# A change to a kernel

A Trainium2 kernel in raw Bass. Each change is traced through the code before it is run; then its result is given, and at the end why.

## The inputs

From the reference program:

~~~python
D_MODEL = 1024
BATCH = 1
SEQ = 256
DEPTH = 2
MIX_WIDTH = D_MODEL
GDN_HEADS = 4
GDN_HEAD_DIM = 128
GDN_WIDTH = GDN_HEADS * GDN_HEAD_DIM
GDN_CONV = 4
GDN_CHUNK = 64
NSA_HEADS = 8
NSA_KV_HEADS = 2
NSA_HEAD_DIM = 64
NSA_WIDTH = NSA_HEADS * NSA_HEAD_DIM
NSA_KV_WIDTH = NSA_KV_HEADS * NSA_HEAD_DIM
CMP_LEN = 32
CMP_STRIDE = 16
CMP_HIDDEN = 2 * NSA_HEAD_DIM
SEL_BLOCK = 64
N_SELECT = 16
WINDOW = 512
Q_BLOCK = 128
ROPE_THETA = 500000.0
ROT_DIM = NSA_HEAD_DIM // 4
D_FF = 2816
N_ADA = 9
NORM_EPS = 1e-6
IN_SIZES = (3 * GDN_WIDTH, GDN_WIDTH, GDN_HEADS, GDN_HEADS,
            NSA_WIDTH, NSA_KV_WIDTH, NSA_KV_WIDTH, NSA_KV_WIDTH,
            NSA_KV_WIDTH, NSA_KV_WIDTH, NSA_KV_WIDTH, 3 * NSA_HEADS)
IN_WIDTH = sum(IN_SIZES)
N_MIXERS = 2
N_META = 16
BLOCK = 128
EPS = 1e-6
NEG_INF = -1e30
FOX_HEADS = 16
FOX_HEAD_DIM = D_MODEL // FOX_HEADS
FOX_IN = 3 * D_MODEL + FOX_HEADS
FOX_FORGET_BIAS = 2.0
HG_HEADS = 8
HG_KEY_DIM = 128
N_GROUPS = 4
TOP_K = 2
def setup_inputs(seed=0):
    out = dict(first_inputs(seed))
    for name, value in second_inputs(seed + 1).items():
        if name != "x":
            out[name + "_2"] = value
    return out
def setup_inputs(seed=0):
    import zlib
    import numpy as np
    out = dict(_drawn_inputs(seed))
    spreads = {}
    factors = {'norm_g': 2.789,
     'gdn_norm_g': 5.031,
     'cmp_pe_k': 4.696,
     'nsa_norm_g': 4.081,
     'fox_norm_2': 3.613,
     'fox_b_f_2': 2.75,
     'fox_q_norm_2': 4.021,
     'fox_k_norm_2': 7.068,
     'hg_norm_2': 3.996,
     'hg_b_f_2': 64.0,
     'hg_lb_logits_2': 2.976,
     'hg_o_norm_2': 14.468,
     'moe_b_grp_2': 23.765,
     'moe_b_rt_2': 16.221,
     'moe_norm_2': 6.003}
    for name, (base, spread) in spreads.items():
        noise = np.random.default_rng([zlib.crc32(name.encode()), seed]).standard_normal(out[name].shape)
        drawn = base * np.exp(spread * noise) if base else spread * noise
        out[name] = jnp.asarray(drawn.astype(out[name].dtype))
    for name, factor in factors.items():
        out[name] = (out[name] * factor).astype(out[name].dtype)
    return out
~~~

## The kernel

This version passes the check below. Parts that the changes do not touch are left out, as marked.

~~~python
from contextlib import ExitStack
import numpy as np
import concourse.bass as bass
from concourse import mybir
P = 128
D = 1024
KC = D // P
T1 = 256
META = 16
T2 = T1 + META
DEPTH = 2
NADA = 9 * D // P
# ... lines 13 to 15 left out
NE = 32
W = 64
SLOTS = 2 * T2
# ... lines 19 to 24 left out
RING = 8
COLS = 256
SLAB = KC * COLS
NEG = -1e30
KT2 = ((0, META), (META, P), (META + P, P))
# ... lines 30 to 39 left out
    at, out = 0, {}
# ... lines 41 to 44 left out
CONST, NCONST = layout([("ident", P), ("ones", P), ("upper", P), ("negrow", T2), ("strict", P), ("blk64", P),
# ... lines 46 to 63 left out
    for at, layer, first in (((0, 0), 0, ADA_PART), ((0, 1), 1, 0), ((1, 0), 1, FFN_SHARE)):
# ... lines 65 to 75 left out
def slab_plan(stages):
    out = []
    for st in stages:
        if st[0] == "ada":
            out += [("ada", st[1], s, "pe") for s in range(st[2], st[3])]
        elif st[0] == "ffn":
            out += [("gate", st[1], st[2], 0, "pe"), ("up", st[1], st[2], 0, "pe")]
            for s in range(FFN_STEPS):
# ... lines 84 to 86 left out
                layer, lo, hi = ada_share(st[1], st[2], s)
# ... lines 88 to 120 left out
def arrivals(plan):
    count, out = [0] * RING, []
    for i in range(len(plan)):
        slot = i % RING - (1 if i and paired(plan, i - 1) else 0)
# ... lines 125 to 217 left out
def slab_array(s, a):
    k = s[0]
    part = lambda w, i, at=0: rows(w[:, at + i * COLS:at + (i + 1) * COLS], KC)
# ... lines 221 to 320 left out
        assert key not in seen, key
# ... lines 322 to 324 left out
def build(nc, ap, stages, marks):
    plan = slab_plan(stages)
    free, arrive = releases(plan), arrivals(plan)
    with ExitStack() as ctx:
        sb = lambda name, shape, dt=F32: ctx.enter_context(nc.sbuf_tensor(name, shape, dt))
        sem = lambda name: ctx.enter_context(nc.semaphore(name))
        def twice(name, shape):
            with nc.sbuf_tensor(name, shape, F32) as plain:
# ... lines 333 to 349 left out
        ps = ctx.enter_context(nc.psum_tensor("ps", [P, 8, 512], F32))
        col = lambda name, i=0, n=1: vec[:, VEC[name][0] + i:VEC[name][0] + i + n]
        cst = lambda name, i=0, n=P: const[:, CONST[name][0] + i:CONST[name][0] + i + n]
        ident, ones, upper = cst("ident"), cst("ones"), cst("upper")
        eps = cst("eps", 0, 1)
        def view(at, *shape, whole=arena):
            n = int(np.prod(shape))
            v = whole[:, at:at + n]
            if len(shape) == 1:
                return v
            names = "abcd"[:len(shape)]
            return v.rearrange(f"p ({' '.join(names)}) -> p {' '.join(names)}", **dict(zip(names, shape)))
# ... lines 362 to 371 left out
        slot_loaded = [sem(f"slot{i}_loaded") for i in range(RING)]
        def slab_here(eng, i):
            slot, value = arrive[i]
            eng.wait_ge(slot_loaded[slot], value)
# ... lines 376 to 409 left out
        def stepper(engine, l=None, path="sparse"):
            eng = {"pe": nc.tensor, "act": nc.scalar, "dve": nc.vector}[engine]
            name = (lambda e: e + "_step") if l is None else (lambda e: f"{path}_{e}{l}")
            def mark(ins, *key):
                marks.put(name(engine), key)
                ins.then_inc(s[name(engine)], 1)
            def await_(other, *key):
                eng.wait_ge(s[name(other)], marks.value(name(other), key))
# ... lines 418 to 420 left out
        bank = lambda i, n=512: ps[:, i, 0:n]
        xs = lambda n: x[:, :, T2 - n:T2]
        QI, QO, ZS, NQK, VC, KC2, VT, SMALL = 0, 3108, 6180, 7204, 8996, 9252, 10276, 10788
        UU, PPP, LO = 0, 1024, 2048
        KCMP, HC, VCMP, CB = SMALL + 264, 11108, 11168, 11296
        VB, KBE, KD, DECT, LL, QE, TT, OT, NW, STATE, VN = (11300, 12324, 13348, 14372, 15396, 16420, 17444, 18468,
# ... lines 427 to 449 left out
        before = lambda q, e: sum(j[4] == e for j in jobs[:job_at[q]])
# ... lines 451 to 489 left out
        RT, GT, GTT, GSEL, GBC = 0, 480, 576, 848, 1392
        MM, OH, POS, PRD, STARTS, CNT, INTS = 1936, 2032, 2224, 2320, 2512, 2544, 2580
        XE, PM, PRQ, ROWS, HTOK, XS, SILE, HTE, HIDE, YSB, GE, GTMP = (2620, 3644, 5276, 5470, 6560, 9632, 14496, 15008,
# ... lines 493 to 497 left out
        POSQ, SLOT, SLQ, GATE = GBC, RT + 392, RT + 398, RT + 404
# ... lines 499 to 508 left out
        part = lambda at, *shape: view(at, *shape, whole=arena_parts)
# ... lines 510 to 544 left out
        def _(pe):
# ... lines 546 to 548 left out
            def slab_in(i):
                slot, at = arrive[i]
                pe.wait_ge(slot_loaded[slot], at if trip[0] is None else trip[0] * (24 // RING * 16) + at)
# ... lines 552 to 596 left out
            def gdn(q, l):
# ... lines 598 to 629 left out
                tri, uu, pp, lo = view(TT, 8, P), view(UU, 8, P), view(PPP, 8, P), view(LO, 8, P)
                for lev in range(LEVELS):
                    for t in range(2):
                        await_("dve", q, "lo", lev, t)
# ... lines 634 to 705 left out
            def nsa_rope(q, l):
                nqk = view(NQK, 7, T1)
                for j in range(7):
                    mm = nc.tensor.matmul(ps[:, 4 + j // 2, j % 2 * T1:j % 2 * T1 + T1], cst("rope"), nqk[:, j],
# ... lines 710 to 721 left out
            def attention(q, st):
# ... lines 723 to 742 left out
                def turn(n):
# ... lines 744 to 749 left out
                    for e in range(2):
                        for c, (k0, kn, _) in enumerate(vv[e]):
# ... lines 752 to 754 left out
                def values(n):
# ... lines 756 to 763 left out
                    for e in range(2):
                        for c, (k0, kn, v) in enumerate(vv[e]):
# ... lines 766 to 777 left out
            def turn_outputs(q, st):
                for i, (at, qn) in enumerate(KT1):
# ... lines 780 to 788 left out
            def fox_sum(q, d):
                await_("act", q, "fsq", d)
                fox_bank7(q, f"s{d}")
                mark(nc.tensor.matmul(bank(7, T2), cst("blk64"), sq[:, d % 8, :], start=True, stop=True), q, "fss", d)
            def fox_turn(q, c):
                await_("dve", q, "o", c // 2 * 6 + 5)
                fox_bank7(q, f"t{c}")
                for i, (at, qn) in enumerate(KT2):
# ... lines 797 to 799 left out
            def fox_logits(q):
                for t, (at, size) in enumerate(KT2):
# ... lines 802 to 805 left out
            def fox_forget(q):
                lf = view(LF, 3, FOXH)
                await_("dve", q, "lf", 2)
                for t, (at, size) in enumerate(KT2):
                    for u in range(t + 1):
                        un = KT2[u][1]
# ... lines 812 to 814 left out
                for t, (at, size) in enumerate(KT2):
                    for u in range(t + 1):
                        un = KT2[u][1]
# ... lines 818 to 820 left out
            def hg_scan(q, st, slab, job):
                sc, kd, kdt, stt = view(HSC, 8, P), view(HKD, 8, P), view(HKDT, 8, P), view(HST, 8, P)
                qeb, hv = view(HQE, 8, P), view(HV, 3, D)
                hq, hk = view(HQ, KC, T2), view(HK, KC, T2)
                for t, (at, n) in enumerate(KT2):
# ... lines 826 to 891 left out
            def token_rows(q, g):
                half, t = divmod(g, 3)
                at, size = KT2[t]
                if g == 5:
                    await_("dve", q, "lg")
                for i in range(4):
                    mm = nc.tensor.transpose(ps[0:size, g, i * P:(i + 1) * P], h[:, 4 * half + i, at:at + size], ident)
                mark(mm, q, "htok", g)
            def sort_tokens(q, l):
                m3 = view(MM, 3, NE)
                await_("dve", q, "m")
                for u in range(3):
                    un = KT2[u][1]
                    mm = nc.tensor.matmul(ps[:, 7, 0:NE], ones[0:un], m3[0:un, u], start=(u == 0), stop=(u == 2))
                mark(mm, q, "count")
                for t in range(3):
                    for u in range(t + 1):
                        un = KT2[u][1]
                        mm = nc.tensor.matmul(ps[:, 6, NE * t:NE * t + NE], (upper if u == t else ones)[0:un], m3[0:un, u],
                                              start=(u == 0), stop=(u == t))
# ... lines 912 to 923 stand in the diff
                        for w, rows_of in enumerate((hi, lo)):
                            mm = nc.tensor.matmul(bank(banks[k % 4], T2), rows_of[0:size, t, k * P:(k + 1) * P],
                                                  pm[0:size, t, half * T2:(half + 1) * T2], start=(t == 0 and w == 0),
                                                  stop=(t == 2 and w == 1))
                    mark_at(mm, q, "xs", half, k)
            def slot_rows(q):
                await_("dve", q, "gates")
                for t, (at, size) in enumerate(KT2):
                    for v, c in enumerate((SLQ, SLQ + 1, GATE, GATE + 1)):
# ... lines 933 to 936 left out
            def sparse_pe(q, l, slab):
                mark2, await2 = stepper("pe", l)
                xe, hte, hide = view(XE, 2, KC, W), view(HTE, 2, 2 * P), view(HIDE, 2, 2, P)
                ysb, ge = view(YSB, 2, 512), view(GE, 2, T2)
                def up_part(e, k):
                    if k == 0:
                        await2("act", "xe", e)
                        if e >= 2:
                            await2("dve", "hte", e - 2)
                    for hh in range(2):
                        slab_here(pe, slab + up_at(e, k, hh))
                    for c in range(4):
                        for hh in range(2):
                            wt = slab_view(slab + up_at(e, k, hh), 4)
                            mm = nc.tensor.matmul(ps[W * hh:W * hh + W, e % 2, :], xe[:, e % 2, 4 * k + c], wt[:, c],
                                                  start=(k == 0 and c == 0), stop=(k == 1 and c == 3))
                    mm.then_inc(s["xu"], 1)
                def turn(e):
                    await2("dve", "hte", e)
                    if e:
                        await2("dve", "hide", e - 1)
                    for j in range(2):
                        mm = nc.tensor.transpose(ps[:, 2, j * P:(j + 1) * P], hte[:, e % 2, j * P:(j + 1) * P], ident)
                    mark2(mm, "turn", e)
                def down_part(e):
                    await2("dve", "hide", e)
                    if e:
                        await2("act", "ysb", e - 1)
                    for hh in range(2):
                        slab_here(pe, slab + down_at(e, hh))
                        wt = slab_view(slab + down_at(e, hh), 2)
                        for j in range(2):
                            for dh in range(2):
                                mm = nc.tensor.matmul(ps[W * dh:W * dh + W, 3, :], hide[:, e % 2, j, W * hh:W * hh + W],
# ... lines 971 to 973 left out
                def combine(e):
                    if e == 0:
                        for k in range(4, KC):
                            await2("act", q, "xs", 1, k)
                    await2("act", "ysb", e)
                    await2("dve", "ge", e)
                    for i in range(4):
                        n = 8 * e + 2 * i
                        if n >= 4:
                            pe.wait_ge(s["moe_x"], MOE_ADDS * l + 2 * (n - 2))
                        for dh in range(2):
                            rows64 = slice(W * dh, W * dh + W)
# ... lines 986 to 993 stand in the diff
                        up_part(e + 1, 0)
# ... lines 995 to 1005 stand in the diff
            def route(q, l, h_at):
                wr = col("wr", l * KC * 36, KC * 36).rearrange("p (k n) -> p k n", k=KC)
                for k in range(KC):
# ... lines 1009 to 1013 left out
                for t, at in enumerate((0, META, META + P)):
# ... lines 1015 to 1019 left out
            def dense_pe(q, l, slab):
                steps = 2 * NE
                mark2, await2 = stepper("pe", l, "dense")
                def up(k):
                    ex, hh = divmod(k, 2)
# ... lines 1025 to 1042 left out
                def down(k):
                    ex, hh = divmod(k, 2)
# ... lines 1045 to 1061 left out
                def step(k):
                    if k + 1 < steps:
                        if (k + 1) % 2 == 0:
# ... lines 1065 to 1072 stand in the diff
                mark2(mm, "gt")
                spread_gates(0)
                up(0)
# ... lines 1076 to 1081 left out
                    trip[0] = None
                for k in range(steps - 8, steps):
                    step(k)
# ... lines 1085 to 1091 stand in the diff
                    dense_pe(q, l, slab)
                with pe.Else():
                    sparse_pe(q, l, slab)
# ... lines 1095 to 1118 left out
            def ada_cols(n, j):
                pe.wait_ge(s["ada_acc"], n + 1)
                pick = cst("sel", 0, 1) if n < ADA_PART else ones[:, 0:1]
# ... lines 1122 to 1125 left out
            def mix_cols(q, st, lo, hi):
                for j in range(lo, hi):
                    ada_cols(ada_before(q) + j, j)
            def share_cols(st, step, n, m):
                _, lo, hi = ada_share(st[1], st[2], step)
                if hi > lo:
                    pe.wait_ge(s["ada_col"], m)
                    for j in range(hi - lo):
                        ada_cols(n + j, j)
                return n + hi - lo, m + (hi > lo)
# ... lines 1136 to 1139 left out
            def up_split(t, i, n, first=False, h_at=None):
                for f in range(2):
# ... lines 1142 to 1144 left out
                    for j in range(2):
                        if f == 0:
                            pe.wait_ge(s["w_lo"], split_at[i + j] + 1)
                        hi, lo = hi_slab(i + j), low_view(i + j)
                        cols = slice(f * P, (f + 1) * P)
                        for k in range(KC):
                            if h_at is not None and f == 0 and j == 0:
                                pe.wait_ge(s["h_lo"], h_at + k + 1)
                            mm = thirds(ps[:, u % 3, j * T1:j * T1 + n], hi[:, k, cols], lo[:, k, cols], hh_hi[:, k],
                                        hh_lo[:, k], k == 0, k == KC - 1)
                    mm.then_inc(s["up_done"], 1)
            def down_split(q, t, i, n, a):
                hi, lo = hi_slab(i, 2), low_view(i, 2)
                pe.wait_ge(s["hid_done"], 2 * t + 2)
                pe.wait_ge(s["w_lo"], split_at[i] + 1)
                for d in range(KC):
                    cols = slice(d * P, (d + 1) * P)
                    for f in range(2):
                        mm = thirds(ps[:, 3 + d // 2, d % 2 * T1:d % 2 * T1 + n], hi[:, f, cols], lo[:, f, cols],
# ... lines 1164 to 1170 left out
            for q, st in enumerate(stages):
# ... lines 1172 to 1191 left out
                if st[0] == "ffn":
# ... lines 1193 to 1195 left out
                    for a in range(FFN_STEPS):
# ... lines 1197 to 1203 left out
                        _, lo, hi = ada_share(st[1], st[2], a)
                        slab += 1 + hi - lo
# ... lines 1206 to 1281 left out
        def _(act):
# ... lines 1283 to 1290 left out
            def split_hi(i):
# ... lines 1292 to 1296 left out
                nc.scalar.copy(hi_slab(i), slab_view(i)).then_inc(s["w_hi"], 1)
# ... lines 1298 to 1300 left out
            def gdn(q, l):
# ... lines 1302 to 1340 left out
                for lev in range(LEVELS):
                    for t in range(2):
# ... lines 1343 to 1345 left out
                        mark(nc.scalar.copy(pp[:, 4 * t:4 * t + 4], ps[:, t, :].rearrange("p (a n) -> p a n", a=4)),
# ... lines 1347 to 1356 left out
                mark(nc.scalar.copy(vn[:, 0:4], four(2)), q, "vn", 0)
                await_("pe", q, "state")
                mark(nc.scalar.copy(st1, four(4)), q, "state")
                await_("pe", q, "o", 0)
                mark(nc.scalar.copy(ot[:, :, 0:P], four(5)), q, "ot", 0)
                await_("pe", q, "vn", 1)
                mark(nc.scalar.copy(vn[:, 4:8], four(3)), q, "vn", 1)
                await_("pe", q, "o", 1)
                mark(nc.scalar.copy(ot[:, :, P:T1], four(6)), q, "ot", 1)
# ... lines 1366 to 1373 left out
            def nsa_blocks(q, l, job):
# ... lines 1375 to 1377 left out
                for c, src in enumerate((nqk[:, 4], view(VC, T1))):
                    for g in range(2):
                        nc.scalar.copy(kc2[0:64, c, g, :], src[64 * g:64 * g + 64, :])
                        ins = nc.scalar.copy(kc2[64:128, c, g, 0:T1 - 1], src[64 * g:64 * g + 64, 1:T1])
                mark(ins, q, "kc2")
            def attention(q, st):
# ... lines 1384 to 1397 left out
                def copy(n):
                    br, i, j = units[n]
                    _, _, vv, tiles, keys = attn_operands(st, br, i, j)
                    qn = tiles[i][1]
                    await_("pe", q, "turn", n)
                    if n >= 2:
                        await_("pe", q, "pv", n - 2)
                    for e in range(2):
                        c = 0
                        if vv[e][0][1] < P:
                            kn = vv[e][0][1]
                            ins = nc.scalar.copy(pt[0:kn, n % 2, e, 0:qn], turn_bank(st, e, 0, qn)[0:kn])
                            c = 1
                        if c < len(vv[e]):
                            m = len(vv[e])
                            ins = nc.scalar.copy(pt[:, n % 2, e, c * P:m * P], turn_bank(st, e, c * P, m * P))
                    mark(ins, q, "pt", n)
                return exp, copy
# ... lines 1416 to 1422 left out
            def take_outputs(q, st):
                for i, (at, qn) in enumerate(KT1):
# ... lines 1425 to 1438 left out
            def value_in(q, job, i):
                idx = stage_jobs(("fox",))[i][1]
                act.wait_ge(s["proj_done"], job + i + 1)
                size = KT2[idx[1]][1]
                nc.scalar.copy(view(FV, 3, D)[0:size, idx[1], idx[0] * COLS:(idx[0] + 1) * COLS],
                               ps[0:size, (job + i) % 2, 0:COLS]).then_inc(s["proj_act"], 1)
            def fox_forget(q):
                a, b = view(LF + 48, 3, FOXH), view(LF + 96, 3, FOXH)
                for t, (at, size) in enumerate(KT2):
                    await_("dve", q, "fabs", t)
                    mark(nc.scalar.activation(b[0:size, t], b[0:size, t], ACT.Exp), q, "fe", t)
                for t, (at, size) in enumerate(KT2):
# ... lines 1451 to 1455 left out
            def fox_output(q, c):
                await_("pe", q, "y_att", c)
                mark(nc.scalar.copy(view(FY, KC, T2)[:, c], bank(7, T2)), q, "y_att", c)
            def hg_act(q, job, st):
# ... lines 1460 to 1463 left out
                def take(i):
# ... lines 1465 to 1471 left out
                    elif kind == "hv":
                        size = KT2[idx[1]][1]
                        ins = nc.scalar.copy(view(HV, 3, D)[0:size, idx[1], idx[0] * COLS:(idx[0] + 1) * COLS],
                                             ps[0:size, (job + i) % 2, 0:COLS])
                    else:
                        ins = nc.scalar.copy(hgt[:, idx], src)
# ... lines 1478 to 1480 left out
                nc.scalar.preload_act_table_set("natural_log_exp_and_others")
# ... lines 1482 to 1486 left out
                for t, (at, n) in enumerate(KT2):
# ... lines 1488 to 1504 left out
                    for k, i in enumerate(range(*hg_jobs[t])):
# ... lines 1506 to 1508 left out
                    if t:
                        await_("pe", q, "hs", t, 5)
                        for c in (0, 64):
                            nc.scalar.copy(sc[c:c + 32, :, c + 32:c + 64],
                                           ps[c:c + 32, 2, 0:256].rearrange("p (h n) -> p h n", h=8))
                        await_("pe", q, "hs", t, 6)
                        nc.scalar.copy(sc[0:64, :, 64:128], ps[0:64, 3, :].rearrange("p (h n) -> p h n", h=8))
                    wide = min(n, 32)
                    await_("dve", q, "hacc", t, min(levels, 5) - 1)
                    for c in range(0, n, wide):
                        ins = nc.scalar.copy(sc[c:c + wide, :, c:c + wide], near[c:c + wide, :, 0:wide])
                    mark(ins, q, "hsum", t)
                    if t < 2:
# ... lines 1522 to 1524 left out
                        for b in range(2):
                            ins = nc.scalar.copy(kdt[0:n, 4 * b:4 * b + 4],
# ... lines 1527 to 1532 left out
                    for b in range(2):
                        ins = nc.scalar.copy(ho[:, 4 * b:4 * b + 4, at:at + n],
                                             ps[:, 6 + b, :].rearrange("p (a n) -> p a n", a=4)[:, :, 0:n])
                    mark(ins, q, "ho", t)
                nc.scalar.preload_act_table_set("natural_log_exp_and_others")
                await_("act", q, "ho", 2)
                for b in range(2):
                    mark(nc.scalar.activation(sq[:, 4 * b:4 * b + 4], ho[:, 4 * b:4 * b + 4], ACT.Square), q, "hosq", b)
                for c in range(KC):
                    await_("pe", q, "hon", c)
# ... lines 1543 to 1551 stand in the diff
                    mark_at(nc.scalar.copy(xs[:, k, half * T2:(half + 1) * T2], bank(banks[k % 4], T2)), q, "xs", half, k)
            def sparse_act(q, l):
                mark2, await2 = stepper("act", l)
                sile, ysb = view(SILE, 2, 2 * P), view(YSB, 2, 512)
                def gather(e):
                    at = act.value_load(expert_at(e), min_val=0, max_val=SLOTS)
                    if e >= 2:
                        act.wait_ge(s["xu"], 2 * NE * l + 2 * (e - 1))
                    mark2(nc.scalar.copy(view(XE, 2, KC, W)[:, e % 2], view(XS, KC, SLOTS + W)[:, :, bass.ds(at, W)]),
                          "xe", e)
                def silu_e(e):
                    act.wait_ge(s["xu"], 2 * NE * l + 2 * e + 2)
                    if e >= 2:
                        await2("dve", "hte", e - 2)
                    mark2(nc.scalar.activation(sile[:, e % 2], ps[:, e % 2, 0:STEP], ACT.Silu), "sile", e)
                def take_y(e):
                    act.wait_ge(s["xd"], 2 * NE * l + 2 * e + 2)
# ... lines 1569 to 1581 stand in the diff
                        silu_e(e + 1)
                    take_y(e)
            def route(q, l):
                await_("pe", q, "lgt")
                mark(nc.scalar.copy(view(GSEL, T2)[0:36], ps[0:36, 4, 0:T2]), q, "lgt")
                hi = part(HTOK, 3, D)
                for g in range(6):
                    half, t = divmod(g, 3)
# ... lines 1590 to 1595 stand in the diff
                mark(nc.scalar.activation(view(PAIR, 3), view(PAIR, 3), ACT.Exp), q, "pair")
            def dense_act(q, l):
                steps = 2 * NE
                mark2, await2 = stepper("act", l, "dense")
                def gates(e):
                    w(f"gb_ps{l}", e + 1, 4)
                    nc.scalar.copy(view(GBC, 2, T2)[:, e % 2], bank(6, T2)).then_inc(s[f"gb_ready{l}"], 1)
# ... lines 1603 to 1616 left out
                await2("pe", "gt")
                mark2(nc.scalar.copy(view(GTT, T2)[0:NE], ps[0:NE, 7, 0:T2]), "gtt")
# ... lines 1619 to 1623 left out
                        step(k)
                    trip[0] = None
                for k in range(steps - 8, steps):
# ... lines 1627 to 1633 stand in the diff
                    dense_act(q, l)
                with act.Else():
                    sparse_act(q, l)
            def norm_root(q, n_norm, n):
                name, value = written[q]
                nc.scalar.preload_act_table_set("natural_log_exp_and_others")
# ... lines 1640 to 1644 left out
                link(nc.scalar.activation(rstd[:, 0:n], bank(norm_bank(stages, q), n), ACT.Ln, scale=1.0 / D, bias=eps))
# ... lines 1646 to 1664 left out
            for q, st in enumerate(stages):
                slab = slab_at[q]
                if st[0] == "ada":
                    norm_root(q + 1, 0, norm_of(stages[q + 1])[0])
                    for a in range(ADA_PART):
# ... lines 1670 to 1672 left out
                        nc.scalar.copy(acc[:, a % 4, :], ps[:, 4 + a % 2, 0:COLS]).then_inc(s["ada_acc"], 1)
# ... lines 1674 to 1681 left out
                if shift:
                    nc.scalar.preload_act_table_set("silu_and_others")
# ... lines 1684 to 1700 left out
                elif st[0] == "mix":
                    job = job_at[q]
                    qi, zs, nqk = view(QI, 12, T1 + 3), view(ZS, 4, T1), view(NQK, 7, T1)
                    def evict(i):
# ... lines 1705 to 1710 left out
                        nc.scalar.copy(dst, bank((job + i) % 4, T1)).then_inc(s["proj_act"], 1)
                    for i in range(14):
                        evict(i)
                    nc.scalar.preload_act_table_set("natural_log_exp_and_others")
# ... lines 1715 to 1718 left out
                    exp, copy = attention(q, st)
# ... lines 1720 to 1722 left out
                    for i in range(2, 8):
                        evict(14 + i)
                        exp(i - 2)
                        copy(i - 2)
                    zc, ec, cb = view(ZC, 2, 2 * NCMP), view(EC, 2, 2 * NCMP), view(CB, 2)
                    for c in range(2):
                        act.wait_ge(s["proj_done"], job + 23 + c)
                        b = (job + 22 + c) % 4
                        mark(nc.scalar.copy(cb[:, c:c + 1], ps[:, b, 64:65]), q, "cb", c)
# ... lines 1732 to 1737 left out
                        copy(6 + c)
                    await_("pe", q, "kcmp")
                    for e in range(2):
                        nc.scalar.copy(view(KCMP, NCMP)[64 * e:64 * e + 64],
                                       ps[0:64, (job + 22) % 4, e * NCMP:(e + 1) * NCMP])
                    await_("pe", q, "vcmp")
                    mark(nc.scalar.copy(view(VCMP, 2 * 64)[0:NCMP], ps[0:NCMP, (job + 23) % 4, 0:2 * 64]), q, "cmp")
                    for i in range(8):
                        evict(24 + i)
                        for n_unit in (8 + 2 * i, 9 + 2 * i):
                            exp(n_unit)
                            copy(n_unit)
# ... lines 1750 to 1752 left out
                elif st[0] == "fox":
                    job = job_at[q]
                    nc.scalar.preload_act_table_set("natural_log_exp_and_others")
# ... lines 1756 to 1765 left out
                    exp, copy = attention(q, st)
                    n_units = len(attn_units(st))
                    exp(0)
                    for n_unit in range(n_units):
                        copy(n_unit)
# ... lines 1771 to 1788 left out
        def _(dve):
# ... lines 1790 to 1834 left out
            def gdn(q, l, job):
# ... lines 1836 to 1911 left out
                tri, uu, lo = view(TT, 8, P), view(UU, 8, P), view(LO, 8, P)
# ... lines 1913 to 1922 left out
                        mark(nc.vector.tensor_tensor(lo[:, s4], dd[:, s4], m4, ALU.mult), q, "lo", lev, t)
# ... lines 1924 to 1978 left out
            def attention(q, st):
# ... lines 1980 to 1984 left out
                def softmax_max(n):
# ... lines 1986 to 1991 left out
                    if keys == NCMP:
                        mask = cst("cneg", i * NCMP, NCMP)[0:qn]
                    elif qn < P:
                        mask = cst("negrow", T2 - P, qn)[0:qn]
                    else:
                        mask = cst("negrow", T2 - keys, keys)[0:qn]
# ... lines 1998 to 2068 left out
            def fox_forget(q):
                lf, a, b = view(LF, 3, FOXH), view(LF + 48, 3, FOXH), view(LF + 96, 3, FOXH)
                for t, (at, size) in enumerate(KT2):
# ... lines 2072 to 2077 left out
                for t, (at, size) in enumerate(KT2):
# ... lines 2079 to 2081 left out
            def fox_rows(q):
                for t, (at, size) in enumerate(KT2):
                    await_("pe", q, "cq", t)
                    mark(nc.vector.tensor_copy(view(CQ, 3, FOXH)[0:size, t], ps[0:size, 4 + t, 0:FOXH]), q, "cqc", t)
            def hg_dve(q, job):
# ... lines 2087 to 2107 left out
                for t, (at, n) in enumerate(KT2):
# ... lines 2109 to 2116 left out
                def masked(t, n, lev):
                    wide = min(n, 32)
                    await_("pe", q, "hs", t, lev)
                    m = cst("near", 32 * (lev + 1), wide)[0:n].rearrange("p (a n) -> p a n", a=1).to_broadcast([n, 8, wide])
# ... lines 2121 to 2126 left out
                    part = hg_tmp[0:n, lev % 2, :, 0:wide]
                    if lev >= 2:
                        await_("dve", q, "hacc", t, lev - 2)
                    elif t:
                        await_("dve", q, "hacc", t - 1, min(KT2[t - 1][1].bit_length() - 1, 5) - 1)
                    mark(nc.vector.tensor_tensor(part, src, m, ALU.mult), q, "hmask", t, lev)
                    await_("dve", q, "hmask", t, lev)
                    mark(nc.vector.tensor_tensor(near[0:n, :, 0:wide], near[0:n, :, 0:wide], part, ALU.add),
                         q, "hacc", t, lev)
                for t, (at, n) in enumerate(KT2):
# ... lines 2137 to 2140 left out
                    def differences(lev):
# ... lines 2142 to 2145 left out
                        elif t:
                            await_("pe", q, "hs", t - 1, KT2[t - 1][1].bit_length() - 2)
                        m = n // (2 * sz)
                        for half in range(2):
                            ref = bv[:, :, :, 0, sz - 1:sz].to_broadcast([P, 8, m, sz])
                            ins = nc.vector.tensor_tensor(ev[:, :, :, half], bv[:, :, :, half], ref, ALU.subtract)
# ... lines 2152 to 2197 left out
                                                    op1=ALU.mult), q, "hon")
                await_("dve", q, "hon")
                mark(nc.vector.tensor_tensor(h[:], ho, hgt, ALU.mult), q, "y_hg")
# ... lines 2201 to 2220 stand in the diff
                pos, posq = view(POS, 3, NE), view(POSQ, 3, NE)
# ... lines 2222 to 2229 stand in the diff
                await_("dve", q, "ends")
                mark(nc.vector.tensor_tensor(starts, starts, cnt, ALU.subtract), q, "starts")
                await_("pe", q, "rank")
# ... lines 2233 to 2236 left out
                mark(nc.vector.scalar_tensor_tensor(out=posq, in0=over3(cst("iota", 0, NE)), scalar=float(W), in1=pos,
# ... lines 2238 to 2242 left out
                mark(nc.vector.tensor_tensor(prq, oh, over2(posq), ALU.mult), q, "prq")
                await_("dve", q, "prd")
                mark(nc.vector.tensor_reduce(view(SLOT, 3, 2), pr, X_AXIS, ALU.add), q, "slot")
# ... lines 2246 to 2253 stand in the diff
                mark(nc.vector.tensor_reduce(view(GSUM, 3), view(GEXP, 3, 4), X_AXIS, ALU.add), q, "gsum")
                await_("act", q, "pair")
                await_("dve", q, "gsum")
                mark(nc.vector.scalar_tensor_tensor(out=view(GDEN, 3), in0=pair, scalar=1.0, in1=view(GSUM, 3),
                                                    op0=ALU.add, op1=ALU.mult), q, "gden")
                await_("dve", q, "gden")
# ... lines 2260 to 2266 stand in the diff
                sile, hte, hide = view(SILE, 2, 2 * P), view(HTE, 2, 2 * P), view(HIDE, 2, 2 * P)
                ge, tmp, rows4 = view(GE, 2, T2), view(GTMP, 2, T2), view(ROWS, 4, T2)
                def hidden_e(e):
                    await2("act", "sile", e)
                    if e >= 2:
                        await2("pe", "turn", e - 2)
                    mark2(nc.vector.tensor_tensor(hte[:, e % 2], ps[:, e % 2, STEP:2 * STEP], sile[:, e % 2], ALU.mult),
                          "hte", e)
                def take_turn(e):
                    await2("pe", "turn", e)
                    if e >= 2:
                        dve.wait_ge(s["xd"], 2 * NE * l + 2 * (e - 1))
                    mark2(nc.vector.tensor_copy(hide[:, e % 2], ps[:, 2, 0:2 * P]), "hide", e)
                def gate_rows(e):
                    if e:
                        await2("dve", "ge", e - 1)
                    for j in range(2):
                        mark2(nc.vector.scalar_tensor_tensor(out=tmp[:, j], in0=rows4[:, j], scalar=cst("slot_id", e, 1),
                                                             in1=rows4[:, 2 + j], op0=ALU.is_equal, op1=ALU.mult),
                              "gtmp", e, j)
                    if e >= 2:
                        await2("pe", "add", e - 2, 3)
                    await2("dve", "gtmp", e, 1)
                    mark2(nc.vector.tensor_tensor(ge[:, e % 2], tmp[:, 0], tmp[:, 1], ALU.add), "ge", e)
                def add(e):
                    for i in range(4):
                        await2("pe", "add", e, i)
# ... lines 2294 to 2299 left out
                await2("pe", "rows")
                mark2(nc.vector.tensor_copy(view(ROWS, 4, T2), ps[:, 4:8, 0:T2]), "rows")
                await2("dve", "rows")
# ... lines 2303 to 2311 left out
            def first_of(q, name, values, top, cand, index, onehot, n):
                wide = lambda v: v.rearrange("p (t a) -> p t a", a=1).to_broadcast([P, 3, n])
                rev = cst("rev", PER_GROUP - n, n).rearrange("p (a n) -> p a n", a=1).to_broadcast([P, 3, n])
                mark(nc.vector.tensor_reduce(top, values, X_AXIS, ALU.max), q, name + "max")
                await_("dve", q, name + "max")
                mark(nc.vector.tensor_tensor(cand, values, wide(top), ALU.is_equal), q, name + "eq")
# ... lines 2318 to 2322 left out
                mark(nc.vector.tensor_tensor(onehot, rev, wide(index), ALU.is_equal), q, name + "oh")
            def route(q, l):
# ... lines 2325 to 2349 left out
                for j, top in enumerate((top1, top2)):
# ... lines 2351 to 2357 left out
            def dense_dve(q, l):
# ... lines 2359 to 2392 left out
                mark2, await2 = stepper("dve", l, "dense")
# ... lines 2394 to 2396 left out
                mark2(nc.vector.tensor_tensor(view(PRD, 3, 2, NE), oh, each, ALU.mult), "og")
                await2("dve", "og")
                mark2(nc.vector.tensor_tensor(view(GT, 3, NE), view(PRD, 3, 2, NE)[:, :, 0], view(PRD, 3, 2, NE)[:, :, 1],
# ... lines 2400 to 2413 left out
            def moe_dve(q, l):
# ... lines 2415 to 2418 left out
                with dve.If(most > W):
# ... lines 2420 to 2433 left out
            def ada_col(l, lo, hi, slabs):
                dve.wait_ge(s["ada_ps"], slabs)
                nc.vector.tensor_tensor(mod[:, l, 2 * lo:2 * hi], ps[:, 7, 300:300 + 2 * (hi - lo)],
                                        col("ada_b", l * NADA + 2 * lo, 2 * (hi - lo)), ALU.add)\
# ... lines 2438 to 2470 left out
            def rope_tables():
# ... lines 2472 to 2476 left out
                lo = float(np.float32(two_pi - hi - mid))
# ... lines 2478 to 2496 left out
            for q, st in enumerate(stages):
# ... lines 2498 to 2514 left out
                if st[0] == "ffn":
# ... lines 2516 to 2525 left out
                    for a in range(FFN_STEPS):
# ... lines 2527 to 2530 left out
                        if a:
                            layer, lo, hi = ada_share(st[1], st[2], a - 1)
# ... lines 2533 to 2535 left out
                        layer, lo, hi = ada_share(st[1], st[2], a)
# ... lines 2537 to 2645 left out
~~~

## The check

Each version is built for the chip and then run in the instruction-level simulator with its race detector on. The run must end, and the outputs must be finite and agree with the reference within bounds. A version can fail by a data race, a semaphore race, a deadlock, NaN or inf, wrong values, a read of memory that it has not written, or a refusal by the build. The simulator fills memory that was never written with NaN and refuses most reads of bytes that still belong to an earlier tile.

## Change 1, to the kernel above

~~~diff
--- before.py
+++ after.py
@@ -912,12 +912,22 @@
                 mark(mm, q, "rank")
                 for g in range(6):
                     await_("act", q, "htok", g)
-            def gather(q, half, mark_at, wait_at, banks):
+            def gather_first(q):
+                pm = part(PM, 3, SLOTS)
+                for t in range(3):
+                    await_("dve", q, "pm0", t)
+                await_("act", q, "plain", 5)
+                for k in range(KC):
+                    for t, (at, size) in enumerate(KT2):
+                        mm = nc.tensor.matmul(ps[:, 6, k * W:k * W + W], view(XS, 3, D)[0:size, t, k * P:(k + 1) * P],
+                                              pm[0:size, t, 0:W].bitcast(F32), start=(t == 0), stop=(t == 2))
+                mark(mm, q, "xs0")
+            def gather(q, half, ks, mark_at, wait_at, banks):
                 hi, lo, pm = part(HTOK, 3, D), part(HTLO, 3, D), part(PM, 3, SLOTS)
                 for t in range(3):
                     wait_at("dve", q, "pm", half, t)
-                for k in range(KC):
-                    wait_at("dve", q, "lo", 2 + 3 * (k // 4))
+                for k in ks:
+                    wait_at("dve", q, "lo", 5)
                     if k >= 4:
                         wait_at("act", q, "xs", half, k - 4)
                     for t, (at, size) in enumerate(KT2):
@@ -986,8 +996,15 @@
                             mm = nc.tensor.matmul(ps[:, 4 + 2 * (i % 2) + dh, 0:T2], ysb[rows64, e % 2, i * P:(i + 1) * P],
                                                   ge[rows64, e % 2], start=True, stop=True)
                         mark2(mm, "add", e, i)
+                ready = lambda engine, *key: (await2 if engine == "act" else await_)(engine, *key)
+                sort = lambda half, ks: gather(q, half, ks, mark2, ready, (4, 5, 6, 7))
+                await_("dve", q, "lo", 5)
                 up_part(0, 0)
+                sort(0, range(4))
                 up_part(0, 1)
+                sort(0, range(4, KC))
+                for k in range(4, KC):
+                    await2("act", q, "xs", 0, k)
                 mark2(slot_rows(q), "rows")
                 for e in range(NE):
                     if e + 1 < NE:
@@ -995,11 +1012,14 @@
                     turn(e)
                     if e == 0:
                         await2("dve", "rows")
-                        gather(q, 1, mark2, lambda engine, *key: (await2 if engine == "act" else await_)(engine, *key),
-                               (4, 5, 6, 7))
+                        sort(1, range(2))
                     if e + 1 < NE:
                         up_part(e + 1, 1)
+                    if e == 0:
+                        sort(1, range(2, 5))
                     down_part(e)
+                    if e == 0:
+                        sort(1, range(5, KC))
                     if e:
                         combine(e - 1)
                 combine(NE - 1)
@@ -1065,8 +1085,7 @@
                             spread_gates((k + 1) // 2)
                         up(k + 1)
                     down(k)
-                for k in range(4, KC):
-                    await_("act", q, "xs", 0, k)
+                await_("dve", q, "lo", 5)
                 await2("dve", "gt")
                 for t, (at, size) in enumerate(KT2):
                     mm = nc.tensor.transpose(ps[0:NE, 7, at:at + size], view(GT, 3, NE)[0:size, t], ident[0:size, 0:size])
@@ -1085,7 +1104,7 @@
             def moe_pe(q, l, slab, h_at):
                 route(q, l, h_at)
                 sort_tokens(q, l)
-                gather(q, 0, mark, await_, (6, 7, 0, 1))
+                gather_first(q)
                 await_("dve", q, "ints")
                 most = pe.value_load(most_at, min_val=0, max_val=T2)
                 with pe.If(most > W):
@@ -1543,9 +1562,9 @@
                     mark(nc.scalar.activation(sq[:, c], bank(c % 4, T2), ACT.Ln, scale=1.0 / P, bias=eps), q, "hon0", c)
                 await_("act", q, "hon0", KC - 1)
                 mark(nc.scalar.activation(sq[:], sq[:], ACT.Exp, scale=-0.5), q, "hon")
-            def take_sorted(q, half, mark_at, wait_at, banks):
+            def take_sorted(q, half, ks, mark_at, wait_at, banks):
                 xs = view(XS, KC, SLOTS + W)
-                for k in range(KC):
+                for k in ks:
                     wait_at("pe", q, "xs", half, k)
                     if half == 1 and k == 0:
                         await_("dve", q, "xpad")
@@ -1569,13 +1588,21 @@
                     if e >= 2:
                         await2("pe", "add", e - 2, 3)
                     mark2(nc.scalar.copy(ysb[:, e % 2], ps[:, 3, :]), "ysb", e)
-                await_("act", q, "xs", 0, KC - 1)
-                gather(0)
+                sort = lambda half, ks: take_sorted(q, half, ks, mark2, await2, (4, 5, 6, 7))
+                await_("pe", q, "xs0")
+                mark2(nc.scalar.copy(view(XE, 2, KC, W)[:, 0], ps[:, 6, :].rearrange("p (k n) -> p k n", k=KC)), "xe", 0)
+                nc.scalar.preload_act_table_set("silu_and_others")
+                sort(0, range(KC))
+                await2("act", q, "xs", 0, KC - 1)
                 gather(1)
                 silu_e(0)
-                take_sorted(q, 1, mark2, await2, (4, 5, 6, 7))
+                sort(1, range(5))
+                silu_e(1)
+                take_y(0)
+                sort(1, range(5, KC))
                 await2("act", q, "xs", 1, KC - 1)
-                for e in range(NE):
+                gather(2)
+                for e in range(1, NE):
                     if e + 2 < NE:
                         gather(e + 2)
                     if e + 1 < NE:
@@ -1590,6 +1617,11 @@
                     size = KT2[t][1]
                     await_("pe", q, "htok", g)
                     mark(nc.scalar.copy(hi[0:size, t, 4 * half * P:4 * (half + 1) * P], ps[0:size, g, :]), q, "htok", g)
+                for g in range(6):
+                    half, t = divmod(g, 3)
+                    size = KT2[t][1]
+                    mark(nc.scalar.copy(view(XS, 3, D)[0:size, t, 4 * half * P:4 * (half + 1) * P], ps[0:size, g, :]),
+                         q, "plain", g)
                 await_("dve", q, "gx")
                 mark(nc.scalar.activation(view(GEXP, 12), view(GEXP, 12), ACT.Exp), q, "gexp")
                 await_("dve", q, "pair")
@@ -1627,7 +1659,6 @@
                     step(k)
             def moe_act(q, l):
                 route(q, l)
-                take_sorted(q, 0, mark, await_, (6, 7, 0, 1))
                 await_("dve", q, "ints")
                 most = act.value_load(most_at, min_val=0, max_val=T2)
                 with act.If(most > W):
@@ -2201,20 +2232,23 @@
             def low_rows(q, g):
                 half, t = divmod(g, 3)
                 size = KT2[t][1]
-                await_("act", q, "htok", g)
+                await_("act", q, "plain", g)
                 cut = slice(4 * half * P, 4 * (half + 1) * P)
                 mark(nc.vector.tensor_tensor(part(HTLO, 3, D)[0:size, t, cut], ps[0:size, g, :],
                                              part(HTOK, 3, D)[0:size, t, cut].bitcast(F32), ALU.subtract), q, "lo", g)
-            def place(q, half):
-                io = cst("iota", half * T2, T2)
+            def place(q, a, b, *key):
+                io = cst("iota", a, b - a)
                 for t, (at, size) in enumerate(KT2):
                     slot = view(SLOT, 3, 2)[0:size, t]
-                    pm = part(PM, 3, SLOTS)[0:size, t, half * T2:(half + 1) * T2]
-                    mark(nc.vector.tensor_scalar(pm, io[0:size], slot[:, 0:1], None, ALU.is_equal), q, "p2", half, t)
-                    await_("dve", q, "p2", half, t)
+                    pm = part(PM, 3, SLOTS)[0:size, t, a:b]
+                    mark(nc.vector.tensor_scalar(pm, io[0:size], slot[:, 0:1], None, ALU.is_equal), q, "p2", a, t)
+                for t, (at, size) in enumerate(KT2):
+                    slot = view(SLOT, 3, 2)[0:size, t]
+                    pm = part(PM, 3, SLOTS)[0:size, t, a:b]
+                    await_("dve", q, "p2", a, t)
                     mark(nc.vector.scalar_tensor_tensor(out=pm, in0=io[0:size], scalar=slot[:, 1:2],
                                                         in1=pm.bitcast(F32),
-                                                        op0=ALU.is_equal, op1=ALU.add), q, "pm", half, t)
+                                                        op0=ALU.is_equal, op1=ALU.add), q, *key, t)
             def sort_tokens(q, l):
                 m3, oh = view(MM, 3, NE), view(OH, 3, 2, NE)
                 starts, cnt, rank = view(STARTS, NE), ps[:, 7, 0:NE], ps[:, 6, 0:3 * NE].rearrange("p (t n) -> p t n", t=3)
@@ -2222,8 +2256,6 @@
                 pr, prq = view(PRD, 3, 2, NE), view(PRQ, 3, 2, NE)
                 over3 = lambda v: v.rearrange("p (a n) -> p a n", a=1).to_broadcast([P, 3, NE])
                 over2 = lambda v: v.rearrange("p t (a n) -> p t a n", a=1).to_broadcast([P, 3, 2, NE])
-                for g in range(3):
-                    low_rows(q, g)
                 await_("pe", q, "count")
                 mark(nc.vector.tensor_tensor_scan(starts, ones[:, 0:NE], cnt, 0.0, ALU.mult, ALU.add), q, "ends")
                 mark(nc.vector.tensor_reduce(view(CNT + NE, 1), cnt, X_AXIS, ALU.max), q, "most")
@@ -2246,8 +2278,9 @@
                 await_("dve", q, "prq")
                 mark(nc.vector.tensor_reduce(view(SLQ, 3, 2), prq, X_AXIS, ALU.add), q, "slots")
                 await_("dve", q, "slot")
-                place(q, 0)
-                for g in range(3, 6):
+                place(q, 0, W, "pm0")
+                place(q, W, T2, "pm", 0)
+                for g in range(6):
                     low_rows(q, g)
                 pair, gate = view(PAIR, 3), view(GATE, 3, 2)
                 await_("act", q, "gexp")
@@ -2260,7 +2293,8 @@
                 mark(nc.vector.reciprocal(gate[:, :, 0], view(GDEN, 3)), q, "gate1")
                 await_("dve", q, "gate1")
                 mark(nc.vector.tensor_tensor(gate[:, :, 1], gate[:, :, 0], pair, ALU.mult), q, "gates")
-                place(q, 1)
+                place(q, T2, SLOTS, "pm", 1)
+                await_("pe", q, "xs0")
                 mark(nc.vector.memset(view(XS, KC, SLOTS + W)[:, :, SLOTS:], 0.0), q, "xpad")
             def sparse_dve(q, l):
                 mark2, await2 = stepper("dve", l)
~~~

### Trace

1. The diff in order.
   - PE `gather_first`: 24 matmuls into bank 6, reading XS as (3, D) and PM columns 0:64, mark `xs0`.
   - PE `gather`: takes a k list, and every k waits on `lo` 5.
   - `sparse_pe`: waits `lo` 5. Half 0 moves into banks 4..7 around `up_part(0, 1)`. Half 1 is cut into k 0..1, 2..4, 5..7.
   - `dense_pe`: the wait on `xs` 0 becomes `lo` 5.
   - `moe_pe`: calls `gather_first`.
   - ACT `take_sorted`: takes a k list.
   - `sparse_act`: XE slot 0 comes from bank 6, silu table preload, new order.
   - ACT `route`: six `plain` copies into XS.
   - `moe_act`: no half 0 take.
   - DVE: `low_rows` waits `plain`; `place` takes column ranges (`pm0`, `pm` 0, `pm` 1); all `low_rows` come after the first placements; `xpad` waits `xs0`.

2. Space. XS starts at 9632 and holds KC*(SLOTS+W) = 8*608 = 4864, ending at 14496 = SILE. The plain rows take 3*1024 = 3072, so 9632..12704, inside XS. HTOK is 6560..9632, adjacent. PM is 3644 + 1632 = 5276, XE is 2620 + 1024 = 3644. Nothing is newly allocated.

3. Does anything still own 9632..12704 when ACT writes `plain`? Each copy follows the wait on PE `htok`, which transposes the normalised `h`. That depends on the previous stage having finished its output. The printed routing buffers (RT to INTS) lie below 2620. HTLO's offset is left out. In the old order, half 0 columns were copied into XS while HTLO was still needed for half 1, so a shared range would already have destroyed rows. No printed line conflicts.

4. `gather_first` operands. `view(XS,3,D)[0:size, t, k*P:(k+1)*P]` is plain F32 and written by `plain`; `await_("act", q, "plain", 5)` covers all six since ACT is strict FIFO and the mark is on the copy. The other operand is `pm[0:size, t, 0:W].bitcast(F32)`, F32 as well, and all three `pm0` marks are awaited. Sizes are 16, 128, 128 on both sides. Output is 128 partitions by 64 columns, with eight groups filling exactly 512 columns.

5. Does `start=True` for k=1 damage k=0? The Trainium skill's PSUM page says the flag clears written-bits over the bank but not data. The k=0 group is already stopped after its third matmul, and no group is interleaved with another. The data of all eight remain.

6. Bank 6 also held `rank` in columns 0:96. DVE derives `pos`, `prd` and `slot` from it, and `place(q, 0, W, "pm0")` waits on `slot`. A satisfied `pm0` therefore follows the rank reads. Bank 7's `cnt` reads come earlier still in DVE order.

7. `place` ranges. Calls are (0, 64), (64, 272), (272, 544). `p2` keys carry a = 0, 64, 272, all distinct. The second operation waits on its own `p2`. `gather` half 0 reads columns 0:272: 0:64 was covered by `pm0` in `gather_first`, 64:272 by `pm` 0. The placement of 64:272 may overlap PE's read of 0:64, but the bytes are disjoint.

8. Token banks 0..5 now have two ACT reads and one DVE read. `low_rows(g)` waits `plain` g, after both ACT reads of that bank, so ACT and DVE never read one bank together. PE writes only banks 6 and 7 until `await_("dve", q, "lo", 5)`. Both branches have that wait before banks 0..5 are written.

9. Overwriting the plain rows. ACT sorted copies go to XS k*608 + 0..271, over the plain rows. ACT first does `await_("pe", q, "xs0")`, which marks the last matmul. PE matmuls complete in program order, so all 24 reads are over. DVE's pad memset touches k*608 + 544..607, also inside the plain rows for k up to 4; its new `await_("pe", q, "xs0")` closes that.

10. XE slot 0. The copy rearranges bank 6 to (8, 64), matching XE's (KC, W). Expert 0 starts at slot 0 (`starts` = ends - count), so these are the columns that `gather(0)` would take. The key remains ("xe", 0). PE `up_part(0, 0)` waits on it, so `sort(0, range(4))` may reuse bank 6 at k=2. `gather(1)` follows the self-wait on `xs` 0 7; with at most 64 rows per expert its window ends by column 128, inside half 0.

11. Half 0 in the sparse branch. PE k=0..3 use banks 4..7; banks 4 and 5 were freed by `lo` 5. k=4..7 wait on ACT `xs` 0 0..3 through `ready`, which picks `await2`, and ACT marks with `mark2`: same stream. `slot_rows` overwrites banks 4..7 only after PE waits for `xs` 0 4..7.

12. Order by hand at e=0.
    - PE: `up_part(1, 0)` needs `xe` 1, which ACT gives after half 0. `turn(0)` needs `hte` 0, from `silu_e(0)`, whose xu count 2 was met by `up_part(0, 0)` and `(0, 1)`. After DVE `rows`, half 1 k=0,1 go to banks 4,5.
    - Then `up_part(1, 1)`, k=2,3 and k=4 (waits ACT `xs` 1 0), then `down_part(0)`.
    - ACT meanwhile takes k=0..4, all issued before `down_part(0)`, then `silu_e(1)` with xu 4 already due, then `take_y(0)` with xd 2.
    - PE k=5,6,7 wait ACT `xs` 1 1..3, all in ACT's first five. ACT takes 5..7 after `take_y(0)`.

13. Could DVE close a cycle? If its unseen loop runs `hidden_e(1)` before `take_turn(0)`, it needs `sile` 1. That needs only PE through k=4 and `up_part(1, 1)`, both before `down_part(0)`. If the other way round, `hide` 0 needs only `turn(0)`. Neither order waits on k=5..7.

14. e=1: PE `up_part(2, 0)` needs `xe` 2, given by `gather(2)` after ACT's `xs` 1 7, which PE sorted at e=0. `combine(0)` waits `xs` 1 4..7 before reusing banks 4..7. ACT's loop from e=1 runs `gather(3)`, `silu_e(2)`, `take_y(1)`; the last trip e=31 runs only `take_y(31)`. No expert is missed or repeated. Weight slabs are consumed in the old order: up(0,0), up(0,1), up(1,0), up(1,1), down(0).

15. Is late HTLO reading safe? k=5..7 of half 1 now run beside ACT's write of YSB slot 0. SILE, HTE, HIDE, YSB, GE and GTMP follow from 14496 by their view sizes. HTLO's offset is not printed, so an overlap there cannot be fully excluded. 3072 columns starting at YSB would also cross GE and GTMP, whose writes could already run beside the old sort.

16. Dense branch. Nothing reads bank 6's `xs0` data, and `spread_gates` rewrites it from PE itself. ACT's visible first write to GTT follows PE `gt`, which follows DVE's `gt` and hence `xpad`. The removed half 0 marks are absent from the main streams for both branches, so later values stay consistent. The silu preload sits before Silu, with only copies between; the Trainium skill says copy is in every set.

17. Weighing. No fault follows from the printed lines. The riskiest access is the reuse of XS for plain rows, closed by the two `await_("pe", q, "xs0")` lines. The remaining doubt is HTLO's hidden offset and the hidden DVE loop. The forecast is that the run ends with matching values.

Verdict before the run: it passes the check (chance of passing: 84 in 100).

### Result

The version passed the check. It also gave the right result on a Trainium2 chip.

## Why change 1 passed

A near version failed with a data race:

~~~text
PsumBankConflict: PSUM bank conflict (core 0): DVE READ(ps) and the earlier PE WRITE(ps) both use PSUM bank 2, partitions 0-31, and nothing orders them: the earlier instruction is PE instruction #8964 and engine DVE is only synchronized with PE instructions through #8958.
Prior Instruction I-11442 :  PE Matmult out=[dt.float32@ps_set+1088:[[4096, 128], [1, 64]]] in=[dt.float32@arena_parts_set+4732:[[21640, 128], [1, 64]], dt.float32@arena_set+11808:[[21640, 128], [1, 128]]] start_tensor_calc=False stop_tensor_calc=True tile_size=(128, 128) tile_position=(0, 0) 
[cut]
~~~

From that version to this one:

~~~diff
--- before.py
+++ after.py
@@ -920,5 +920,5 @@
                 for k in range(KC):
                     for t, (at, size) in enumerate(KT2):
-                        mm = nc.tensor.matmul(ps[:, 2, k * W:k * W + W], view(XS, 3, D)[0:size, t, k * P:(k + 1) * P],
+                        mm = nc.tensor.matmul(ps[:, 6, k * W:k * W + W], view(XS, 3, D)[0:size, t, k * P:(k + 1) * P],
                                               pm[0:size, t, 0:W].bitcast(F32), start=(t == 0), stop=(t == 2))
                 mark(mm, q, "xs0")
@@ -999,4 +999,5 @@
                 ready = lambda engine, *key: (await2 if engine == "act" else await_)(engine, *key)
                 sort = lambda half, ks: gather(q, half, ks, mark2, ready, (4, 5, 6, 7))
+                await_("dve", q, "lo", 5)
                 up_part(0, 0)
                 sort(0, range(4))
@@ -1590,5 +1591,5 @@
                 sort = lambda half, ks: take_sorted(q, half, ks, mark2, await2, (4, 5, 6, 7))
                 await_("pe", q, "xs0")
-                mark2(nc.scalar.copy(view(XE, 2, KC, W)[:, 0], ps[:, 2, :].rearrange("p (k n) -> p k n", k=KC)), "xe", 0)
+                mark2(nc.scalar.copy(view(XE, 2, KC, W)[:, 0], ps[:, 6, :].rearrange("p (k n) -> p k n", k=KC)), "xe", 0)
                 nc.scalar.preload_act_table_set("silu_and_others")
                 sort(0, range(KC))
@@ -2294,4 +2295,5 @@
                 mark(nc.vector.tensor_tensor(gate[:, :, 1], gate[:, :, 0], pair, ALU.mult), q, "gates")
                 place(q, T2, SLOTS, "pm", 1)
+                await_("pe", q, "xs0")
                 mark(nc.vector.memset(view(XS, KC, SLOTS + W)[:, :, SLOTS:], 0.0), q, "xpad")
             def sparse_dve(q, l):
~~~

The easiest place to break was the PSUM bank of `gather_first`. DVE marks `pm0` and only afterwards runs `low_rows`, which reads token banks 0 to 5, so a PE that waits on `pm0` and `plain` is not behind those reads.

The passing version writes `ps[:, 6, k * W:k * W + W]`. Bank 6 last held `rank`. DVE derives `slot` from it before `place(q, 0, W, "pm0")`, so the `pm0` wait closes those reads.

The near version wrote `ps[:, 2, ...]`. In its message, `ps_set+1088` is 2*512 + 64, bank 2 and k=1. `arena_set+11808` is 9632 + 2*1024 + 128, so t=2, and `arena_parts_set+4732` is 3644 + 2*544. This is the last matmul of the k=1 group. The other party is a DVE read of bank 2, likely `low_rows(q, 2)`, which waited only for `plain`; the DVE instruction is not printed.

The ACT copy into XE moves to bank 6 with it. The added `await_("dve", q, "lo", 5)` before `up_part(0, 0)` keeps bank 0 from the same overlap; that line alone was not run.

The rule is in the message and in the Trainium skill's PSUM page: two engines on one bank and quadrant need an order, whatever the columns.

The trace in hindsight. The forecast was right. Step 6 decided it: a satisfied `pm0` follows the DVE reads of `rank` in bank 6. Step 8 supplied the other half, that PE stays out of banks 0 to 5 until `lo` 5. Step 17 ranked the reuse of XS as riskiest, while the near run broke on the bank, which steps 6 and 8 had closed. Steps 3 and 15 leaned on the unprinted HTLO offset and step 13 on the unprinted DVE loop; the pass shows neither doubt became a fault in the runs made.

To carry over. When a matmul is moved ahead of other engines' reads of PSUM, check that every reader of its target bank, at any column, is behind a semaphore that the matmul waits on.
